# A change to a kernel

A Trainium2 kernel in Tile. Each change is traced through the code before it is run; then its result is given, and at the end why.

## The inputs

From the reference program:

~~~python
D_MODEL = 1024
BATCH = 1
SEQ = 512
DEPTH = 2
GRID_W = 64
CTX_LEN = 256
N_MIXERS = 3
Q_BLOCK = 128
ROPE_BASE = 10000.0
NORM_EPS = 1e-6
DIFF_DH = 64
DIFF_HEADS = D_MODEL // (2 * DIFF_DH)
GQA_DH = 128
GQA_HEADS = D_MODEL // GQA_DH
GQA_KV_HEADS = max(GQA_HEADS // 4, 1)
GQA_GROUP = GQA_HEADS // GQA_KV_HEADS
GLA_HEADS = 4
GLA_DK = D_MODEL // 2
GLA_DV = D_MODEL
GLA_DK_H = GLA_DK // GLA_HEADS
GLA_DV_H = GLA_DV // GLA_HEADS
GLA_GATE_RANK = 16
GLA_TAU = 16.0
GLA_CHUNK = 64
FFN_HIDDEN = ((8 * D_MODEL // 3 + 255) // 256) * 256
N_A = len(range(0, DEPTH, N_MIXERS))
N_B = len(range(1, DEPTH, N_MIXERS))
N_C = len(range(2, DEPTH, N_MIXERS))
kernel_name = 'hybrid_diff_gqa_gla_prefix_dit'
~~~

The reference program's inputs, by name, type and shape:

~~~text
x: float32 [1, 512, 1024]
c: float32 [1, 1024]
ctx: float32 [1, 256, 1024]
c_ctx: float32 [1024]
ada_w: float32 [2, 1024, 6144]
ada_b: float32 [2, 6144]
norm1_g: float32 [2, 1024]
norm2_g: float32 [2, 1024]
ffn_w_gu: float32 [2, 1024, 5632]
ffn_w_down: float32 [2, 2816, 1024]
diff_w_in: float32 [1, 1024, 3072]
diff_w_out: float32 [1, 1024, 1024]
diff_q_norm: float32 [1, 64]
diff_k_norm: float32 [1, 64]
diff_lambda_q1: float32 [1, 64]
diff_lambda_k1: float32 [1, 64]
diff_lambda_q2: float32 [1, 64]
diff_lambda_k2: float32 [1, 64]
diff_subln: float32 [1, 128]
gqa_w_in: float32 [1, 1024, 1536]
gqa_w_out: float32 [1, 1024, 1024]
gqa_q_norm: float32 [1, 128]
gqa_k_norm: float32 [1, 128]
gla_w_in: float32 [0, 1024, 3072]
gla_gate_w1_fwd: float32 [0, 1024, 16]
gla_gate_w2_fwd: float32 [0, 16, 512]
gla_gate_b_fwd: float32 [0, 512]
gla_gate_w1_bwd: float32 [0, 1024, 16]
gla_gate_w2_bwd: float32 [0, 16, 512]
gla_gate_b_bwd: float32 [0, 512]
gla_out_norm: float32 [0, 256]
gla_w_out: float32 [0, 1024, 1024]
~~~

## The kernel

This version passes the check below. Parts that the changes do not touch are left out, as marked.

~~~python
import math
from contextlib import ExitStack, nullcontext
import concourse.bass as bass
import concourse.tile as tile
from concourse import mybir
from concourse.masks import make_identity
from concourse._compat import with_exitstack
F32 = mybir.dt.float32
F32R = mybir.dt.float32r
I32 = mybir.dt.int32
AF = mybir.ActivationFunctionType
ALU = mybir.AluOpType
AX = mybir.AxisListType
PSUM = bass.MemoryType.PSUM
P = 128
D = 1024
KC = D // P
SEQ = 512
CTX = 256
T = SEQ + CTX
NLAT = SEQ // P
NTB = T // P
HID = 2816
NHC = HID // P
# ... lines 25 to 29 left out
DIFF_DH = 64
DIFF_HEADS = D // (2 * DIFF_DH)
GQA_DH = 128
GQA_HEADS = D // GQA_DH
GQA_KV = max(GQA_HEADS // 4, 1)
GQA_GROUP = GQA_HEADS // GQA_KV
# ... lines 36 to 44 left out
):
    nc = tc.nc
    V, S, G, PE = nc.vector, nc.scalar, nc.gpsimd, nc.tensor
    def dma(dst, src, pin=False):
        d = nc.sync.dma_start(dst, src)
        if pin:
            tc.keep_in_program_order(d)
    const = ctx.enter_context(tc.tile_pool(name="const", bufs=1))
    rawp = ctx.enter_context(tc.tile_pool(name="rawp", bufs=3))
    small = ctx.enter_context(tc.tile_pool(name="small", bufs=3))
    adap = ctx.enter_context(tc.tile_pool(name="adap", bufs=2))
    psum = {
        name: ctx.enter_context(tc.tile_pool(name=f"ps{name}", bufs=2, space=PSUM, reuse_waits="tile"))
        for name in "SPT"
    }
    def raw_tile(name, k, n):
        t = rawp.tile([P, 2048], F32, tag="raw", name=name)
        return t[:, : k * n].rearrange("p (k n) -> p k n", k=k)
    def ps2(name):
        return psum["S"].tile([P, 2, 512], F32, tag="psS", name=name)
    def psb(name, pool="P"):
        return psum[pool].tile([P, 512], F32, tag=f"ps{pool}", name=name)
    pools = {}
    def slab(tag, dt, name, k=1):
        pool, bufs = pools[tag]
        t = pool.tile([P, 2048], dt, tag=tag, name=name, bufs=bufs)
        return t if k == 1 else t.rearrange("p (k n) -> p k n", k=k)
# ... lines 72 to 83 left out
    def mm3(ps, lhi, llo, rhi, rlo, start, stop):
        PE.matmul(ps, lhi, rhi, start=start, stop=False)
        PE.matmul(ps, lhi, rlo, start=False, stop=False)
        PE.matmul(ps, llo, rhi, start=False, stop=stop)
# ... lines 88 to 90 left out
        V.scalar_tensor_tensor(r, m, 1.5, r, op0=ALU.add, op1=ALU.mult)
    def rstd_start(ss, n, width, name):
        m = small.tile([P, width], F32, tag=f"m{width}", name=f"m_{name}")
        r = small.tile([P, width], F32, tag=f"r{width}", name=f"r_{name}")
        V.tensor_scalar(m, ss, 1.0 / n, EPS, op0=ALU.mult, op1=ALU.add)
        S.activation(r, m, AF.Ln)
        S.activation(r, r, AF.Exp, scale=-0.5)
# ... lines 98 to 102 left out
    def x_src(tb):
        return x_in[0, tb * P : (tb + 1) * P, :] if tb < NLAT else ctx_in[0, (tb - NLAT) * P : (tb - NLAT + 1) * P, :]
    class Part:
        def __init__(self, tiles, c0=0, n=None):
            self.tiles, self.cols, self.per = tiles, slice(c0, None if n is None else c0 + n), KC // len(tiles)
        def k(self, k, cols=None):
            return self.tiles[k // self.per][:, k % self.per, cols or self.cols]
        def q(self, q):
            k0 = 4 * q % self.per
            return self.tiles[4 * q // self.per][:, k0 : k0 + 4, self.cols]
    class Act:
        def __init__(self, pfx, lat, cx=None):
            self.t = {}
            self.t[0] = [Part([slab(t, F32R, f"{pfx}lat{h}{q}", 4) for q, t in enumerate(ts)]) for h, ts in zip("hl", lat)]
            if cx:
                self.t[1] = [Part([slab(t, F32R, f"{pfx}ctx{h}", KC)]) for h, t in zip("hl", cx)]
# ... lines 119 to 128 stand in the diff
    ap_e = ape_es.enter_context(tc.tile_pool(name="ape", bufs=1, reuse_waits="tile"))
    ap_v = ape_es.enter_context(tc.tile_pool(name="apv", bufs=1, reuse_waits="tile"))
    es = ExitStack()
    npool = es.enter_context(tc.tile_pool(name="np0", bufs=2, reuse_waits="tile"))
    tb_order = [4, 5, 0, 1, 2, 3]
    xt0 = {tb: npool.tile([P, D], F32, tag="xt", name=f"xt{tb}") for tb in tb_order[:2]}
    R_C, R_CC, R_SUB = 0, 8, 16
    rows_c = npool.tile([P, P], F32, tag="rowsc", name="rows_c", bufs=1)
    dma(rows_c[0:8, :], c_in.rearrange("o (k p) -> (o k) p", p=P))
    dma(rows_c[8:16, :], cctx_in.rearrange("(k p) -> k p", p=P))
    dma(rows_c[16:17, :], subln)
    for tb in tb_order[:2]:
        dma(xt0[tb], x_src(tb))
# ... lines 142 to 151 left out
    ps = psb("ps_rowsc", "T")
# ... lines 153 to 155 left out
    cond = const.tile([P, KC, 32], F32, name="cond")
# ... lines 157 to 167 left out
    def gate_load(which):
        g = slab("gate", F32, f"gate0{which}", 2)
        for s in range(2):
            dma(g[:, s, :], grow0[which, s].partition_broadcast(P))
        gates[0, which] = g
    def ada_gate(j):
        ev = ada_mm(0, j, "P")
        row = adap.tile([P, 512], F32, tag="adaev", name=f"adarow0_{j}")
        dma(row[0:2, :], ada_b[0, j * 512 : j * 512 + 512].partition_broadcast(2))
        ps = psb(f"ps_adag0_{j}")
# ... lines 178 to 180 left out
    def ada_steps(l, j, cs, pool, tag, accs):
        accs += [pool.tile([P, 512], F32, tag=tag, name=f"adacc{l}_{j}_{s}") for s in cs]
        for half in range(2):
# ... lines 184 to 193 left out
    def ada_acc(*args):
        accs = []
        for _ in ada_steps(*args, accs):
            pass
        return accs
    def ada_cols(l, j, accs):
        n = len(accs)
        ps = psb(f"ps_adac{l}_{j}")
        for i in range(4):
            for x, acc in enumerate(accs):
                PE.matmul(ps[:, i * n + x : i * n + x + 1], acc[:, i * P : (i + 1) * P], ones_m[:, 0:1], start=True, stop=True)
        b0 = R_B + l * 48 + 4 * j
        V.scalar_tensor_tensor(
            mod[l][:, 4 * j : 4 * j + 4, :n], ps[:, : 4 * n].rearrange("p (i s) -> p i s", i=4), float(P),
            cols[:, b0 : b0 + 4].unsqueeze(2).to_broadcast([P, 4, n]), op0=ALU.mult, op1=ALU.add)
        if j in (3, 9):
            ada_scale(l, j // 6, ns=n)
    def ada_row(l, j, dst, acc):
        row = adap.tile([P, 512], F32, tag="adaev", name=f"adarow{l}_{j}")
        dma(row[0:1, :], ada_b[l : l + 1, j * 512 : j * 512 + 512])
        ps = psb(f"ps_adar{l}_{j}")
        PE.matmul(ps[0:1, :], ones_m[:, 0:1], acc, start=True, stop=True)
        V.scalar_tensor_tensor(row[0:1, :], ps[0:1, :], float(P), row[0:1, :], op0=ALU.mult, op1=ALU.add)
        dma(dst, row[0:1, :])
    def ada_mm(l, j, bank, wp=()):
        ps = psb(f"ps_ada{l}_{j}", bank)
        for half in range(2):
            if half in wp:
                w = npool.tile([P, 4, 512], F32, tag="aw", name=f"adaw{l}_{j}_{half}", bufs=4)
# ... lines 223 to 230 left out
        ev = adap.tile([P, 512], F32, tag="adaev", name=f"adaev{l}_{j}")
        (S.copy if bank == "P" else V.tensor_copy)(ev, ps)
        return ev
    def ada_chunk(l, j, ev=None, bank="P", wp=()):
        if ev is None:
            ev = ada_mm(l, j, bank, wp)
# ... lines 237 to 243 left out
    def ada_scale(l, which, k0=0, nk=KC, ns=2):
# ... lines 245 to 253 left out
        S.activation(xs, xt, AF.Square, accum_out=ss)
        r = rstd_act(ss, D, 1, f"n{nm}")
        V.tensor_scalar(xs, xt, r, None, op0=ALU.mult)
        return xs
    def norm_t(xs, tb, l, which, banks=None):
# ... lines 259 to 264 left out
                pt = psb(nm, "T") if q or l + which == 2 else ps2(nm)[:, 0, :]
# ... lines 266 to 269 left out
    last_v, last_s, last_m = [None], [None], [None]
    def norm_mod(xs, src, tb, l, which, nv=4):
# ... lines 272 to 284 left out
    def norm_m(xs, src, tb, l, which, hi, lo, nv=4):
# ... lines 286 to 290 left out
    def norm_b(xs, tb, l, which, hi, lo, banks=None):
        norm_m(xs, norm_t(xs, tb, l, which, banks), tb, l, which, hi, lo)
    class Forms:
        def __init__(self, l, halves, tiles):
            self.l, self.halves, self.tiles, self.ht, self.late = l, halves, tiles, {}, []
        def put(self, name, j, src, eng):
            if name not in self.tiles:
                self.late.append((name, j, src, eng))
                return
            t, cs = self.tiles[name], slice(j * P, j * P + P)
            S.copy(t[:, 0, :, cs], src)
            last_v[0] = eng.tensor_sub(t[:, 1, :, cs], src, t[:, 0, :, cs])
        def rest(self, tiles):
            self.tiles.update(tiles)
            for a in sorted(self.late, key=lambda a: a[0]):
                self.put(*a)
        def done(self, xs, tb, banks=None):
            ht = norm_mod(xs, norm_t(xs, tb, self.l, 1, banks), tb, self.l, 1)
            half = 0 if tb in self.halves[0] else 1
            j = self.halves[half].index(tb)
            lo, hi = ht[:, 0:4, :], ht[:, 4:8, :]
            self.ht[half, j] = (lo, hi)
            if half == 0:
                self.put("b11", j, lo, V)
                self.put("b21", j, hi, G)
            else:
                b11, b21 = self.ht[0, j]
                self.put("b22", j, hi, G)
                V.tensor_sub(b11, lo, b11)
                self.put("t1", j, b11, V)
                V.tensor_sub(lo, hi, lo)
                V.tensor_sub(hi, hi, b11)
                self.put("t2", j, hi, G)
                V.tensor_sub(b21, b21, hi)
                self.put("t3", j, lo, V)
                self.put("t4", j, b21, G)
# ... lines 327 to 334 left out
    def o_acc(wt, act, ch, tb, ks, nm):
        ah, al = act.blk(tb)
        ps = psb(f"pso{nm}{ch}{tb}")
# ... lines 338 to 341 left out
    def out_proj(wt, tags, xt, act, tbs, w_dram, g, nm, after, part):
        for ch in range(2):
            if (ch, 0) not in wt:
                o_weights(wt, tags, w_dram, nm, ch)
            for tb in tbs if ch else [t for t in tbs if t not in part] + list(part):
# ... lines 347 to 349 left out
                cs = slice(ch * 512, ch * 512 + 512)
                tmp = xtp.tile([P, 512], F32, tag="xtmp", name=f"xo{nm}{ch}{tb}")
# ... lines 352 to 359 left out
    def ffn(l, xt, act, tbs, g, tags, mid, before, extra, after):
# ... lines 361 to 364 left out
        def down(pi, acts, wd, tbs=tbs):
            for tb in tbs:
                s = 0 if tb < NLAT else 1
                ts_ = slice(tb * P, (tb + 1) * P)
                for ch in range(2):
                    cs = slice(ch * 512, ch * 512 + 512)
# ... lines 371 to 374 left out
                    tmp = xtp.tile([P, 512], F32, tag="xtmp", name=f"xd{l}_{pi}_{tb}_{ch}")
# ... lines 376 to 379 left out
        sil = None
# ... lines 381 to 393 left out
        def load(hc):
            if hc < NHC:
                w = wraw[hc] = raw_tile(f"gu{l}_{hc}", KC, 256)
                for u in range(2):
                    c0 = u * HID + hc * P
                    dma(w[:, :, u * P : u * P + P], w_gu[l, :, c0 : c0 + P].rearrange("(k p) n -> p k n", p=P))
                if hc % PIECE == 0:
                    wraw[hc, "d"] = raw_tile(f"wd{l}_{hc}", PIECE, D)
                    dma(wraw[hc, "d"], w_down[l, hc * P : (hc + PIECE) * P, :].rearrange("(k p) n -> p k n", p=P))
        st = {}
# ... lines 404 to 408 left out
            return whi, wlo, ps2(f"psgu{nm}"), psb(f"psgc{nm}", "T") if ncx else None
# ... lines 410 to 419 left out
        def early(hc, segs):
# ... lines 421 to 423 left out
            half = [[(0, slice(i, i + 256))] for i in range(0, SEQ, 256)]
# ... lines 425 to 434 left out
        for pi, piece in enumerate(pieces):
            for ci, hc in enumerate(piece):
# ... lines 437 to 453 left out
                if sil is None:
                    sil = slab(tags["sil"], F32, f"sil{l}", 2)
# ... lines 456 to 459 left out
                if ci == 0:
                    if tags["a"] is None:
                        aa = slab(tags["al"], F32R, f"a{l}_{pi}", 4)
                        acts = [[aa[:, x * 2 + c, :] for c in range(2)] for x in range(2)]
                    else:
                        acts = []
                        for x in "hl":
                            t = slab(tags["a"] if x == "h" else tags["al"], F32R, f"a{x}{l}_{pi}")
                            acts.append([t[:, c * width : c * width + width] for c in range(2)])
                    wd = [slab("w", F32R, f"d{x}{l}_{pi}", 2) for x in "hl"]
                S.copy(acts[0][ci], sl)
                if hc == NHC - 1 and l + 1 < DEPTH:
                    tc.keep_in_program_order(S.preload_act_table_set("natural_log_exp_and_others"))
                last_v[0] = V.tensor_sub(acts[1][ci], sl, acts[0][ci])
                with tc.issue_after(last_s[0].ins) if pi == 1 else nullcontext():
                    split(wd[0][:, ci, :], wd[1][:, ci, :], wr[:, ci, :])
                if pending is not None:
                    if before is not None:
                        before()
                        before = None
                    cut = len(tbs) - (2 if pi == len(pieces) - 1 else 0)
                    if ci == 0:
                        down(*pending, tbs[:cut])
                    elif cut < len(tbs):
                        down(*pending, tbs[cut:])
            pending = (pi, acts, wd)
        down(*pending)
    RHS = {1: "b11", 2: "b21", 3: "b22", 4: "t4", 5: "t1", 6: "t2", 7: "t3"}
    PLEAD = 7
    def product_order():
        o = [(0, 1), (0, 2), (1, 1), (1, 2), None, (2, 1), (2, 2), (0, 5), (0, 6), (0, 3), (0, 7), (1, 5), (0, 4), (1, 6), (1, 3), (1, 7)]
        o += [(1, 4), (2, 5), (2, 6), (2, 3), (2, 7)]
# ... lines 492 to 498 stand in the diff
        def load(hc):
            if hc < NHC and hc not in raw:
                w = raw[hc] = raw_tile(f"gu{l}_{hc}", KC, 256)
                for u in range(2):
                    c0 = u * HID + hc * P
                    dma(w[:, :, u * P : u * P + P], w_gu[l, :, c0 : c0 + P].rearrange("(k p) n -> p k n", p=P))
        def prep(hc, n):
            w = raw[hc]
            r11, r12, r21, r22 = [w[:, k : k + 4, u : u + P] for u in (0, P) for k in (0, 4)]
            s1 = st_tile(hc)
            if n == 5:
                adds[0].tensor_add(s1, r21, r22)
                adds[1].tensor_sub(r21, r11, r21)
            elif n == 6:
                adds[2].tensor_sub(r11, s1, r11)
# ... lines 514 to 520 stand in the diff
            S.copy(t[:, 0], src)
            (G if n == 4 else V).tensor_sub(t[:, 1], src, t[:, 0])
            if n == 4:
                load(hc + 3)
        def put(hc, half, src):
            dma(a_dram[hc, :, half, :], src)
        preps = [e for e in order if e]
        nprep, puts = 0, []
        for hc in range(3):
            load(hc)
        for i, e in enumerate(order):
            if e is None:
                mid()
                continue
            hc, n = e
            while nprep <= min(i + PLEAD, len(preps) - 1):
                prep(*preps[nprep])
                nprep += 1
            while puts and puts[0][0] <= i - 2:
                put(*puts.pop(0)[1:])
# ... lines 541 to 547 stand in the diff
            w, x = wform.pop((hc, n)), F.tiles[RHS[n]]
            for k in range(4):
                for a_, b_ in ((0, 0), (0, 1), (1, 0)):
                    last_m[0] = PE.matmul(
# ... lines 552 to 558 stand in the diff
                V.tensor_add(g1, ps, c1)
                S.activation(g1, g1, AF.Silu)
            elif n == 5:
                S.copy(c5, ps)
            elif n == 6:
                S.copy(c2, ps)
            elif n == 3:
                V.tensor_add(g2, ps, c2)
                S.activation(g2, g2, AF.Silu)
            elif n == 7:
                V.tensor_add(u2, ps, c5)
                last_v[0] = V.tensor_mul(g2, g2, u2)
                puts.append((i, hc, 1, g2))
# ... lines 572 to 607 stand in the diff
                if b == "S":
                    t = ps2(f"psd{l}_{tb}")
                    ps[tb] = [t[:, 0, :], t[:, 1, :]]
                else:
                    ps[tb] = [psb(f"psd{l}_{tb}_{ch}", b) for ch in range(2)]
# ... lines 613 to 638 stand in the diff
        for kh in range(2):
            w = raw_tile(f"dw{h}_{kh}", 4, 384)
            for i in range(3):
                dma(
                    w[:, :, i * P : (i + 1) * P],
                    dw_in[0, kh * 512 : kh * 512 + 512, i * D + h * P : i * D + h * P + P].rearrange("(k p) n -> p k n", p=P))
            wtile[h, "raw", kh] = w
    def d_split(h, kq):
        w = wtile[h, "raw", kq // 2][:, 2 * (kq % 2) : 2 * (kq % 2) + 2, :]
        hi = apw.tile([P, 2, 384], F32R, tag="dwh", name=f"dwh{h}_{kq}", bufs=WBUF)
        lo = apw.tile([P, 2, 384], F32R, tag="dwl", name=f"dwl{h}_{kq}", bufs=WBUF)
        S.copy(hi, w)
        for k in range(2):
            (V if h == 1 or h == 0 and k == 0 else G).tensor_sub(lo[:, k, :], w[:, k, :], hi[:, k, :])
        wtile[h, kq] = (hi, lo)
    ctab = ap_e.tile([P, 2, NTB, DIFF_DH], F32, name="ctab")
    stab = ap_e.tile([P, 2, NLAT, DIFF_DH], F32, name="stab")
    g64 = npool.tile([P, 2, DIFF_DH], F32, tag="g64", name="g64", bufs=1)
    def load_rows():
        rows = npool.tile([P, P], F32, tag="rowsn", name="rows_n", bufs=1)
        dma(rows[0:16, :], norm1_g.rearrange("l (k p) -> (l k) p", p=P))
        dma(rows[16:32, :], norm2_g.rearrange("l (k p) -> (l k) p", p=P))
        dma(rows[32:128, :], ada_b.rearrange("l (k p) -> (l k) p", p=P))
        ps = psb("ps_rows", "T")
# ... lines 663 to 672 left out
        V.reduce_sum(lsum, lprod, axis=AX.X)
        S.activation(lsum, lsum, AF.Exp)
        V.tensor_sub(lam, lsum[:, 0:1], lsum[:, 1:2])
        V.tensor_scalar(lam, lam, LAMBDA_INIT, None, op0=ALU.add)
# ... lines 677 to 693 left out
    def prep(tb):
        xs = norm_a(npool.tile([P, D], F32, tag="xs", name=f"xs{tb}"), xt0[tb], tb, 0, 0)
        pt = norm_t(xs, tb, 0, 0)
        xk = xt0[tb].rearrange("p (q k n) -> p q k n", q=2, n=P)
        V.tensor_copy(xk[:, 0], pt[0])
        S.copy(xk[:, 1], pt[1])
    for tb in tb_order[:2]:
# ... lines 701 to 712 left out
    ev0 = ada_mm(0, 0, "T", (0, 1))
    load_rows()
    ada_chunk(0, 0, ev=ev0, bank="T")
# ... lines 716 to 720 left out
    for tb in tb_order[:2]:
# ... lines 722 to 725 left out
    for tb in tb_order[:2]:
# ... lines 727 to 729 left out
        for e, tb in enumerate(tbs_):
            xt0[tb] = x2[:, e, :]
    for tb in tb_order[2:]:
# ... lines 733 to 735 left out
    for tb in tb_order[2:]:
        hi, lo = h0.blk(tb)
        if tb % 2 == 0:
            xsl = npool.tile([P, 2, D], F32, tag="aw", name=f"xs{tb}", bufs=4)
        xs = xsl[:, tb % 2, :]
        norm_b(norm_a(xs, xt0[tb], tb, 0, 0), tb, 0, 0, hi, lo)
    es.close()
    dram = ctx.enter_context(tc.tile_pool(name="dram", bufs=1, space=bass.MemoryType.DRAM))
# ... lines 744 to 746 left out
    ap = es.enter_context(tc.tile_pool(name="ap", bufs=1, reuse_waits="tile"))
    gates = {}
    grow0 = dram.tile([2, 2, D], F32, name="grow0")
    grow = dram.tile([2, D], F32, name="grow")
# ... lines 751 to 754 left out
    def mk_ada1(j):
        acc = lambda: ada_acc(1, j, (0, 1) if j < 4 else (0,), adap, "adaev")
        if j // 2 % 3 == 2:
            dst = grow[j // 6 : j // 6 + 1, (j % 2) * 512 : (j % 2) * 512 + 512]
            return acc, lambda accs: ada_row(1, j, dst, accs[0])
        return acc, lambda accs: ada_cols(1, j, accs)
    NB = NTB
    ktile, qtile, vtile, dst, pst, ot = {}, {}, {}, {}, {}, {}
    def d_proj(h, bi):
        tb = tb_order[bi]
        ah, al = h0.blk(tb)
        ps = psb(f"psp{h}_{tb}", "P")
# ... lines 767 to 776 left out
    def d_norm(h, bi):
        tb = tb_order[bi]
        qk = dst[h, bi]
        t1 = ap_e.tile([P, 4, DIFF_DH], F32, tag="t1", name=f"t1_{h}_{tb}", bufs=3)
        ss = small.tile([P, 4], F32, tag="ss4", name=f"ss4_{h}_{tb}")
        S.activation(t1, qk, AF.Square)
        V.reduce_sum(ss, t1, axis=AX.X)
        m_, r = rstd_start(ss, DIFF_DH, 4, f"qk{h}_{tb}")
        dst[h, bi] = (qk, t1, m_, r)
    def d_rope(h, bi):
        tb = tb_order[bi]
        qk, t1, m_, r = dst[h, bi]
# ... lines 789 to 793 left out
        if tb < NLAT:
            t2 = ap_e.tile([P, 4, DIFF_DH], F32, tag="t2", name=f"t2_{h}_{tb}")
            v5 = lambda t: t.rearrange("p g (a h q) -> p g a h q", a=2, h=2)
            for i in range(2):
                gs = slice(2 * i, 2 * i + 2)
                st = stab[:, i, tb].rearrange("p (a h q) -> p a h q", a=2, h=2)
# ... lines 800 to 805 left out
    def d_dup(h, bi):
        tb = tb_order[bi]
        t1 = dst[h, bi]
# ... lines 809 to 815 left out
        tb = tb_order[bi]
        khl, qd = dst.pop((h, bi))
        pk = psb(f"pkq{h}_{tb}", "T")
# ... lines 819 to 831 left out
        tb = tb_order[bi]
# ... lines 833 to 836 left out
                ps = psum["S"].tile([P, 2, 512], F32, tag="psS", name=f"pS{h}_{tb}_{m_}")
# ... lines 838 to 843 left out
            ps = psum["S"].tile([P, 2, 512], F32, tag="psS", name=f"pS{h}_{tb}")
# ... lines 845 to 850 left out
        tb = tb_order[bi]
# ... lines 852 to 870 left out
                ap.tile([P, NTB, 2 * P], F32R, tag=f"aT{x}", name=f"aT{x}{h}_{bi}") for x in "hl"]
# ... lines 872 to 877 left out
        po = psb(f"po{h}_{bi}", "T")
# ... lines 879 to 892 left out
        pm = psum["S"].tile([P, 2, 512], F32, tag="psS", name=f"pm{h}")
# ... lines 894 to 900 left out
        S.activation(sq, mt, AF.Ln, scale=-2.0)
        S.activation(sq, sq, AF.Exp, scale=-0.5)
# ... lines 903 to 909 left out
        V.scalar_tensor_tensor(sq, mt, 1.5, sq, op0=ALU.add, op1=ALU.mult)
        V.scalar_tensor_tensor(o, o, sub_col, sq, op0=ALU.mult, op1=ALU.mult)
# ... lines 912 to 925 left out
    def transpose_probs(a, nk, hi, lo, nm, banks="TT"):
# ... lines 927 to 938 left out
    oT = None
    NSLOT = DIFF_HEADS * NB
    LEAD = NB + 1
    if True:
        for n in range(-LEAD, NSLOT + NB + 3):
# ... lines 944 to 972 left out
            if m < NSLOT:
                d_proj(hm, bm)
            if bi == 5 and 1 <= h <= DIFF_HEADS:
                o_mean(h - 1)
            if bm == 5 and hm + 1 < DIFF_HEADS and n < NSLOT:
                d_split(hm + 1, 3)
            if 0 <= m - 2 < NSLOT:
# ... lines 980 to 988 stand in the diff
    o_weights(wt, wtags, dw_out[0], "0", 0)
    for j in range(6, 10):
        ada0(j)
    for j in (4, 5, 10, 11):
        ada_gate(j)
    for h0_ in range(0, NSPILL, 2):
        w = raw_tile(f"ol{h0_}", 2, T)
        for h in (h0_, h0_ + 1):
            dma(w[:, h - h0_, :], o_spill[h])
        for h in (h0_, h0_ + 1):
            for s, sl in ((0, slice(0, SEQ)), (1, slice(SEQ, T))):
                hi, lo = oT.t[s]
# ... lines 1001 to 1014 stand in the diff
        t = slab("xc" if pr[0] == 4 else "x", F32, f"x{pr[0]}", 2)
# ... lines 1016 to 1022 stand in the diff
            if tb is not None:
                nq.append((tb, norm_a(xslot(tb), xt[tb], tb, l, which)))
            while len(nq) > (0 if flush else lag) and (flush or tb != hold):
                b, xs = nq.pop(0)
                finish(xs, b)
        return after
    def slots(tags, nm, ring=False):
        free = []
        def slot(tb):
            while tags and (ring or not free):
                t = slab(tags.pop(0), F32, f"xs{nm}_{len(tags)}", 2)
                free.extend([t[:, 0, :], t[:, 1, :]])
            free.append(free.pop(0))
            return free[-1] if ring else free.pop()
# ... lines 1037 to 1058 stand in the diff
    if True:
        def norm_rope(ps, nh, tb, i, nm, also=None):
            if not temps:
                t_ = raw_tile("gtemp", 1, 2048)[:, 0, :]
                temps.extend(t_[:, i * 512 : i * 512 + 512].rearrange("p (h d) -> p h d", h=4) for i in range(4))
            q, t1 = [t[:, :nh, :] for t in temps[:2]]
            temps[:] = temps[2:] + temps[:2]
            ss = small.tile([P, nh], F32, tag=f"gss{nh}", name=f"gss{nm}")
            S.copy(q, ps.rearrange("p (h d) -> p h d", h=nh))
            if also:
                split_psum(*also)
            S.activation(t1, q, AF.Square)
            V.reduce_sum(ss, t1, axis=AX.X)
            m_, r = rstd_start(ss, GQA_DH, nh, f"g{nm}")
            if tb < NLAT:
                t2 = xtp.tile([P, 512], F32, tag="xtmp", name=f"gu{nm}").rearrange("p (h d) -> p h d", h=4)[:, :nh, :]
                v5 = lambda t: t.rearrange("p g (a h q) -> p g a h q", a=2, h=2)
                st = gst[:, i, tb, :].rearrange("p (a h q) -> p a h q", a=2, h=2)
                for a in range(2):
                    for hf in range(2):
                        G.tensor_mul(
                            v5(t2)[:, :, a, hf, :], v5(q)[:, :, a, 1 - hf, :],
                            st[:, a, hf, :].unsqueeze(1).to_broadcast([P, nh, GQA_DH // 4]))
# ... lines 1082 to 1086 left out
            if tb < NLAT:
                for h in range(nh):
                    V.scalar_tensor_tensor(
                        t1[:, h, :], t2[:, h, :], r[:, h : h + 1], t1[:, h, :], op0=ALU.mult, op1=ALU.add)
            return t1
        def g_weights(c0, nm, tags):
            wt = []
            for kh in range(2):
                w = raw_tile(f"gw{nm}{kh}", 4, 512)
                dma(w, gw_in[0, kh * 512 : kh * 512 + 512, c0 : c0 + 512].rearrange("(k p) n -> p k n", p=P))
                hi, lo = [slab(tags[kh], F32R, f"gw{x}{nm}{kh}", 4) for x in "hl"]
                for k in range(4):
                    split(hi[:, k, :], lo[:, k, :], w[:, k, :])
                    wt.append((hi[:, k, :], lo[:, k, :]))
            return wt
        def g_proj(wt, tb, nm):
            ah, al = h1.blk(tb)
            ps = psb(f"psg{nm}{tb}", "P")
            for k in range(KC):
                hi, lo = wt[k]
                mm3(ps, ah.k(k), al.k(k), hi, lo, k == 0, k == KC - 1)
            return ps
        def tr(t_, nh, dsts, nm):
            pt = psb(f"pt{nm}", "T")
            for h in range(nh):
# ... lines 1112 to 1118 stand in the diff
        rt = rt[:, :1024].rearrange("p (c t d) -> p c t d", c=2, t=NLAT)
        dma(rt, rope128)
        for i, v in enumerate((gq_norm, gk_norm)):
            dma(g128[:, i, :], v[0].partition_broadcast(P))
        V.tensor_scalar(g128[:, 0, :], g128[:, 0, :], GQA_DH ** -0.5, None, op0=ALU.mult)
        for i in range(2):
            gb = g128[:, i, :].unsqueeze(1).to_broadcast([P, NLAT, GQA_DH])
            V.tensor_mul(gct[:, i], rt[:, 0], gb)
            for hf in range(2):
# ... lines 1128 to 1130 left out
                V.tensor_mul(
                    d_[:, :, :, hf, :], s_[:, :, :, hf, :],
                    g_[:, :, 1 - hf, :].unsqueeze(1).to_broadcast([P, NLAT, 2, GQA_DH // 4]))
        def g_step(pc, tb, pend):
                ps = g_proj(wt, tb, pc)
                if pend is not None:
                    tr(*pend)
                ts_ = slice(tb * P, (tb + 1) * P)
                if pc == "kv":
                    k_ = norm_rope(ps[:, :256], GQA_KV, tb, 1, f"k{tb}", (vv[0][:, tb, :], vv[1][:, tb, :], ps[:, 256:512]))
                    return (k_, GQA_KV, [t[:, :, ts_] for t in kT], f"k{tb}")
                else:
                    q_ = norm_rope(ps, 4, tb, 0, f"q{pc}{tb}")
                    return (q_, 4, [t[:, :, ts_] for t in qT[pc]], f"q{pc}{tb}")
# ... lines 1145 to 1151 stand in the diff
                    pend = g_step(pc, tb, pend)
    pbuf = []
# ... lines 1154 to 1160 stand in the diff
        gst_, pends = {}, []
        tr_at = {2: 0, 3: 1, 5: 2, 7: 3}
        for n in range(NU + LAG):
            h, tb = divmod(n, NLAT)
            if n in tr_at:
                tr(*pends[tr_at[n]])
            if n < NLAT:
                pends.append(g_step(1, n, pend if n == 0 else None))
            if n < NU:
                kv = h // GQA_GROUP
                ts_ = slice(tb * P, (tb + 1) * P)
                ps = psum["S"].tile([P, 2, 512], F32, tag="psS", name=f"pgS{h}_{tb}")
                for o, ks in ((ps[:, 0, :], slice(0, SEQ)), (ps[:, 1, :CTX], slice(SEQ, T))):
                    mm3(o, qT[h // 4][0][:, h % 4, ts_], qT[h // 4][1][:, h % 4, ts_], kT[0][:, kv, ks], kT[1][:, kv, ks], True, True)
                gst_[n] = [ps.rearrange("p a n -> p (a n)")[:, :T]]
            todo = []
# ... lines 1177 to 1183 stand in the diff
                p, l_ = softmax_exp([pbuf[n % 4]], gst_[n], T, f"g{n}")
            finish_lo(todo)
            if n < NU:
                rl = small.tile([P, 1], F32, tag="rl1", name=f"rlg{n}")
                V.reciprocal(rl, l_)
                G.tensor_scalar(p[0], p[0], rl, 0.0, op0=ALU.mult, op1=ALU.add)
                gst_[n] = p[0]
            if n - LAG >= 0 and tb2 % 2 == 1:
                kv = h2_ // GQA_GROUP
                po = psb(f"pgo{n}", "P")
                vs = slice(kv * P, kv * P + P)
                for kb in range(NTB):
                    mm3(po[:, :256], vv[0][:, kb, vs], vv[1][:, kb, vs], aT[0][:, kb, :], aT[1][:, kb, :], kb == 0, kb == NTB - 1)
                os_ = slice((tb2 - 1) * P, (tb2 + 1) * P)
                split_psum(oT1.t[0][0].k(h2_, os_), oT1.t[0][1].k(h2_, os_), po[:, :256])
            if n == NLAT + 2:
                g = slab("gate", F32, "gate1", 2)
# ... lines 1201 to 1226 stand in the diff
    row = np.repeat(np.arange(rows), GRID_W)
    col = np.tile(np.arange(GRID_W), rows)
    half = head_dim // 2
    inv = (ROPE_BASE ** (-np.arange(0, half, 2, dtype=np.float32) / np.float32(half))).astype(np.float32)
    ang = []
    for pos in (row, col):
        a = pos.astype(np.float32)[:, None] * inv[None, :]
# ... lines 1234 to 1237 left out
    return np.ascontiguousarray(tab.reshape(2, NLAT, P, head_dim).transpose(2, 0, 1, 3))
_INS = [
    "x", "c", "ctx", "c_ctx", "ada_w", "ada_b", "norm1_g", "norm2_g", "ffn_w_gu", "ffn_w_down",
# ... lines 1241 to 1243 left out
def kernel(**inputs):
# ... lines 1245 to 1250 left out
    vals += [("rope64", _rope_tables(DIFF_DH)), ("rope128", _rope_tables(GQA_DH))]
    for name, a in vals:
        arrays[f"in_{name}_dram"] = a
        args.append(nc.dram_tensor(f"in_{name}_dram", a.shape, mybir.dt.from_np(a.dtype), kind="ExternalInput").ap())
    args.append(nc.dram_tensor("out_0_dram", (1, SEQ, D), F32, kind="ExternalOutput").ap())
# ... lines 1256 to 1259 left out
~~~

## The check

Each version is built for the chip and then run in the instruction-level simulator with its race detector on. The run must end, and the outputs must be finite and agree with the reference within bounds. A version can fail by a data race, a semaphore race, a deadlock, NaN or inf, wrong values, a read of memory that it has not written, or a refusal by the build. The simulator fills memory that was never written with NaN and refuses most reads of bytes that still belong to an earlier tile. Tile gives a tile its slot at its first write; tiles of one tag take their slots in the order in which the code first writes them, while other ready work may be reordered; a deadlock over slots is found when the kernel is built. The race detector takes semaphore waits and drains, with what follows from them, as order. Queue order serves between TensorE's matmuls and transposes, except in the row-tile case below; on another engine it does not order a compute instruction's write after an earlier compute instruction's read, whatever the distance. It also counts as data races, when nothing orders them, two engines on one PSUM bank and 32-partition quadrant, reads included; two matmuls from different row tiles of one tiling mode into one bank and quadrant; and two Pool instructions in which different Q7 cores both read or both write the same 16 partitions, the cores being counted from each operand's start partition. A wait on an engine's compute instruction covers its earlier compute instructions. Most reads of SBUF or PSUM bytes last written under another tensor's name are refused, padding included.

## Change 1, to the kernel above

~~~diff
--- before.py
+++ after.py
@@ -119,10 +119,17 @@
         def blk(self, tb):
             s, o = (0, tb) if tb < NLAT else (1, tb - NLAT)
             return [Part(t.tiles, o * P, P) for t in self.t[s]]
-    h0p = ctx.enter_context(tc.tile_pool(name="h0p", bufs=1, side="right", reuse_waits="tile"))
-    for t_ in "cde":
-        pools[t_] = (h0p, 2)
-    h0 = Act("h0", ("dd", "ee"), "cc")
+    h0_es = ExitStack()
+    h0p = h0_es.enter_context(tc.tile_pool(name="h0p", bufs=2, side="right", reuse_waits="tile"))
+    class Act0(Act):
+        def __init__(self, pfx):
+            self.t = {0: [], 1: []}
+            for x in "hl":
+                t = h0p.tile([P, KC * T], F32R, tag="h", name=f"{pfx}{x}")
+                lat_ = t[:, : KC * SEQ].rearrange("p (k n) -> p k n", k=KC)
+                self.t[0].append(Part([lat_[:, :4], lat_[:, 4:]]))
+                self.t[1].append(Part([t[:, KC * SEQ :].rearrange("p (k n) -> p k n", k=KC)]))
+    h0 = Act0("h0")
     apw_es = ExitStack()
     apw = apw_es.enter_context(tc.tile_pool(name="apw", bufs=1, side="right", reuse_waits="tile"))
     ape_es = ExitStack()
@@ -492,7 +499,7 @@
         for h in range(3, NHC):
             o += [(h, 1), (h - 1, 4), (h, 2), (h, 5), (h, 6), (h, 3), (h, 7)]
         return o + [(NHC - 1, 4)]
-    def ffn_up(l, F, ev_tile, st_tile, a_dram, adds, mid):
+    def ffn_up(l, F, ev_tile, st_tile, a_dram, adds, mid, step, own):
         th = len(F.halves[0]) * P
         order = product_order()
         raw, wq, wform, ev, psA, psC = {}, [], {}, {}, {}, {}
@@ -514,7 +521,10 @@
             elif n == 3:
                 adds[3].tensor_sub(r12, r12, r11)
             src = {1: r11, 2: r12, 5: s1, 6: r11, 3: r12, 7: r21, 4: r22}[n]
-            if not wq:
+            t = own(hc, n)
+            if t is not None:
+                wq.append(t.rearrange("p (x k n) -> p x k n", x=2, k=4))
+            elif not wq:
                 t = slab("w", F32R, f"wf{l}_{hc}_{n}", 2).rearrange("p a (x k n) -> p a x k n", x=2, k=4)
                 wq.extend([t[:, 0], t[:, 1]])
             t = wform[hc, n] = wq.pop(0)
@@ -541,7 +551,6 @@
             if n == 1:
                 t = [psb(f"psu{l}_{hc}{x}") for x in "ab"] if hc == 2 else ps2(f"psu{l}_{hc}")
                 psA[hc] = t if hc == 2 else [t[:, 0, :], t[:, 1, :]]
-                ev[hc] = ev_tile(hc)
             if n == 5:
                 psC[hc] = psb(f"psc{l}_{hc}", "T")
             ps = {2: lambda: psA[hc][1], 3: lambda: psC[hc], 5: lambda: psC[hc]}.get(n, lambda: psA[hc][0])()[:, :th]
@@ -552,7 +561,9 @@
                         ps, w[:, a_, k, :], x[:, b_, k, :],
                         start=(n in (1, 2, 5) and k == 0 and a_ + b_ == 0),
                         stop=(k == 3 and a_ == 1), skip_group_check=n in (3, 4, 6, 7))
-            c1, c2, c5, g1, g2, u2 = [ev[hc][:, e * th : e * th + th] for e in range(6)]
+            for e_ in {1: (0,), 2: (3,), 5: (2,), 6: (1,), 3: (4,), 7: (5,), 4: ()}[n]:
+                ev[hc, e_] = ev_tile(hc, e_)
+            c1, c2, c5, g1, g2, u2 = [ev.get((hc, e_)) for e_ in range(6)]
             if n == 1:
                 S.copy(c1, ps)
             elif n == 2:
@@ -572,36 +583,49 @@
             else:
                 last_v[0] = V.tensor_mul(g1, g1, ps)
                 puts.append((i, hc, 0, g1))
+            step(i)
         for a in puts:
             put(*a[1:])
         if l + 1 < DEPTH:
             tc.keep_in_program_order(S.preload_act_table_set("natural_log_exp_and_others"))
-    def ffn_down(l, xt, halves, g, a_dram, a_tile, banks, lo_eng, step, after):
+    def ffn_down(l, xt, halves, g, a_dram, a_tile, banks, lo_eng, after):
         th = len(halves[0]) * P
+        seq = [(half, k) for half in range(2) for k in range(NHC)]
+        raws, aw, ww = {}, {}, {}
+        def load(i):
+            if i >= len(seq):
+                return
+            half, k = seq[i]
+            if k % 4 == 0:
+                n = min(4, NHC - k)
+                r = raws["a", half, k] = raw_tile(f"ar{l}_{half}_{k}", 4, th)[:, :n]
+                dma(r, a_dram[k : k + n, :, half, :].rearrange("k p n -> p k n"))
+            if k % 2 == 0:
+                r = raws["w", half, k] = raw_tile(f"wd{l}_{half}_{k}", 2, D)
+                dma(r, w_down[l, k * P : (k + 2) * P, :].rearrange("(k p) n -> p k n", p=P))
+        def prep(i):
+            if i >= len(seq):
+                return
+            half, k = seq[i]
+            if k % 4 == 0:
+                r = raws.pop(("a", half, k))
+                n = r.shape[1]
+                t = a_tile(half * ((NHC + 3) // 4) + k // 4).rearrange("p (x k n) -> p x k n", x=2, k=4)
+                S.copy(t[:, 0, :n], r)
+                V.tensor_sub(t[:, 1, :n], r, t[:, 0, :n])
+                for e in range(n):
+                    aw[half, k + e] = (t[:, 0, e], t[:, 1, e])
+            r = raws["w", half, k - k % 2][:, k % 2]
+            t = slab("w", F32R, f"wd{l}_{half}_{k}x", 2)
+            S.copy(t[:, 0], r)
+            lo_eng.tensor_sub(t[:, 1], r, t[:, 0])
+            ww[half, k] = (t[:, 0], t[:, 1])
+        PREP, LOAD, TAIL = 3, 5, 2
+        for i in range(LOAD):
+            load(i)
+        for i in range(PREP):
+            prep(i)
         for half, tbs in enumerate(halves):
-            items, aw, ww = [], {}, {}
-            def prep(k):
-                if k >= NHC:
-                    return
-                if k % 4 == 0:
-                    n = min(4, NHC - k)
-                    r = raw_tile(f"ar{l}_{half}_{k}", 4, th)[:, :n]
-                    dma(r, a_dram[k : k + n, :, half, :].rearrange("k p n -> p k n"))
-                    t = a_tile(half, k).rearrange("p (x k n) -> p x k n", x=2, k=4)
-                    S.copy(t[:, 0, :n], r)
-                    V.tensor_sub(t[:, 1, :n], r, t[:, 0, :n])
-                    for e in range(n):
-                        aw[k + e] = (t[:, 0, e], t[:, 1, e])
-                if k % 2 == 0:
-                    r = raw_tile(f"wd{l}_{half}_{k}", 2, D)
-                    dma(r, w_down[l, k * P : (k + 2) * P, :].rearrange("(k p) n -> p k n", p=P))
-                    ww["raw"] = r
-                t = slab("w", F32R, f"wd{l}_{half}_{k}x", 2)
-                S.copy(t[:, 0], ww["raw"][:, k % 2])
-                lo_eng.tensor_sub(t[:, 1], ww["raw"][:, k % 2], t[:, 0])
-                ww[k] = (t[:, 0], t[:, 1])
-            for k in range(3):
-                prep(k)
             ps = {}
             for j, tb in enumerate(tbs):
                 b = banks[half][j]
@@ -613,26 +637,28 @@
             def mms(k, tb, ch):
                 j = tbs.index(tb)
                 ts_, cs = slice(j * P, j * P + P), slice(ch * 512, ch * 512 + 512)
-                mm3(ps[tb][ch], aw[k][0][:, ts_], aw[k][1][:, ts_], ww[k][0][:, cs], ww[k][1][:, cs], k == 0, k == NHC - 1)
-            def out(tb, ch):
-                s = 0 if tb < NLAT else 1
-                cs = slice(ch * 512, ch * 512 + 512)
-                tmp = xtp.tile([P, 512], F32, tag="xtmp", name=f"xd{l}_{tb}_{ch}")
-                V.tensor_mul(tmp, ps[tb][ch], gates[g][:, s, cs])
-                last_v[0] = V.tensor_add(xt[tb][:, cs], xt[tb][:, cs], tmp)
-                after(tb, ch)
-            TAIL = 2
+                a, w = aw[half, k], ww[half, k]
+                mm3(ps[tb][ch], a[0][:, ts_], a[1][:, ts_], w[0][:, cs], w[1][:, cs], k == 0, k == NHC - 1)
             for k in range(NHC - TAIL):
-                prep(k + 3)
+                load(half * NHC + k + LOAD)
+                prep(half * NHC + k + PREP)
                 for tb in tbs:
                     for ch in range(2):
                         mms(k, tb, ch)
-                step(half, k)
+            for k in range(NHC - TAIL, NHC):
+                load(half * NHC + k + LOAD)
+            prep(half * NHC + NHC - TAIL + PREP)
             for tb in tbs:
                 for ch in range(2):
                     for k in range(NHC - TAIL, NHC):
                         mms(k, tb, ch)
-                    out(tb, ch)
+                    s = 0 if tb < NLAT else 1
+                    cs = slice(ch * 512, ch * 512 + 512)
+                    tmp = xtp.tile([P, 512], F32, tag="xtmp", name=f"xd{l}_{tb}_{ch}")
+                    V.tensor_mul(tmp, ps[tb][ch], gates[g][:, s, cs])
+                    last_v[0] = V.tensor_add(xt[tb][:, cs], xt[tb][:, cs], tmp)
+                    after(tb, ch)
+            prep(half * NHC + NHC - 1 + PREP)
     wtile = {}
     WBUF = 7
     def d_load(h):
@@ -980,9 +1006,12 @@
                 d_tr(*divmod(m - 2, NB))
             if m == NSLOT - 1:
                 apw_es.close()
-                oT = Act("oT0", ("dd", "ee"), "cc")
-    s2 = ctx.enter_context(tc.tile_pool(name="s2", bufs=1, side="right", reuse_waits="tile"))
-    pools.update(w=(s2, 4), f=(s2, 1))
+                oT = Act0("oT0")
+    s2_es = ExitStack()
+    s2 = s2_es.enter_context(tc.tile_pool(name="s2", bufs=1, side="right", reuse_waits="tile"))
+    pools.update(w=(s2, 4))
+    def half_slab(name, dt=F32):
+        return s2.tile([P, 1024], dt, tag="fa", name=name, bufs=2)
     es.close()
     ape_es.close()
     wt, wtags = {}, ("ww", "ww")
@@ -1001,14 +1030,18 @@
                 split(hi.k(h), lo.k(h), w[:, h - h0_, sl])
     NPAC = 4
     part = {}
-    pac = slab("f", F32, "pac", 4)
+    pac = [half_slab(f"pac{i}").rearrange("p (k n) -> p k n", k=2) for i in range(NPAC // 2)]
     for i, tb in enumerate(tb_order[:NPAC]):
         ps = o_acc(wt, oT, 0, tb, range(NSPILL), "0p")
-        part[tb] = pac[:, i, :]
+        part[tb] = pac[i // 2][:, i % 2, :]
         S.copy(part[tb], ps)
     xtp = ctx.enter_context(tc.tile_pool(name="xtp", bufs=2, reuse_waits="tile"))
     s3 = ctx.enter_context(tc.tile_pool(name="s3", bufs=1, reuse_waits="tile"))
-    pools.update(gate=(s3, 1), x=(s3, 2), l=(s3, 4), k=(s3, 2), xc=(s3, 1), g=(s3, 2))
+    pools.update(gate=(s3, 1), x=(s3, 2), xc=(s3, 1))
+    up_es, m_es = ExitStack(), ExitStack()
+    bfp = up_es.enter_context(tc.tile_pool(name="bfp", bufs=1, reuse_waits="tile"))
+    eva = up_es.enter_context(tc.tile_pool(name="eva", bufs=2, reuse_waits="tile"))
+    mp = m_es.enter_context(tc.tile_pool(name="mp", bufs=3, reuse_waits="tile"))
     gate_load(0)
     xt = {}
     for pr in ((4, 5), (0, 1), (2, 3)):
@@ -1016,7 +1049,6 @@
         for e, tb in enumerate(pr):
             xt[tb] = t[:, e, :]
             dma(xt[tb], x_src(tb))
-    h2 = Act("h2", ("ll", "ll"), "kk")
     def mk_after(l, which, xslot, finish, lag, hold=None):
         nq = []
         def after(tb, flush=False):
@@ -1037,22 +1069,79 @@
         return slot
     def finish_to(l, which, act):
         return lambda xs, tb: norm_b(xs, tb, l, which, *act.blk(tb))
-    after = mk_after(0, 1, slots(["g", "f"], "01", True), finish_to(0, 1, h2), 1, NLAT - 1)
+    HALVES = ([4, 5, 0], [1, 2, 3])
+    TH = 3 * P
+    form_view = lambda t: t.rearrange("p (x k n) -> p x k n", x=2, k=4)
+    F0 = Forms(0, HALVES, {
+        n: form_view(bfp.tile([P, 8 * TH], F32R, tag=n, name=f"hf0{n}", bufs=1)) for n in ("b11", "b21", "b22")})
+    after = mk_after(0, 1, lambda tb: mp.tile([P, D], F32, tag="m", name=f"xs01{tb}") if tb in HALVES[0] else half_slab(f"xs01{tb}"), lambda xs, tb: F0.done(xs, tb), 1, NLAT - 1)
     out_proj(wt, wtags, xt, oT, tb_order, dw_out[0], gates[0, 0], "0", after, part)
+    tt = [h0p.tile([P, KC * T], F32R, tag="h", name=f"tf{i}") for i in range(2)]
+    F0.rest({n: form_view(tt[i // 2][:, i % 2 * 8 * TH : i % 2 * 8 * TH + 8 * TH]) for i, n in enumerate(("t1", "t2", "t3", "t4"))})
     lat = list(range(NLAT))
-    h1 = []
-    def after0(tb, ch):
-        if ch == 0:
-            return
-        if not h1:
-            h1.append(Act("h1", ("ll", "ll"), "kk"))
-            h1.append(mk_after(1, 0, slots(["w", "f"], "10", True), finish_to(1, 0, h1[0]), 1))
-        h1[1](tb)
-    tags0 = dict(gu="cd", a="g", al="e", sil="f")
-    ffn(0, xt, h2, tb_order, (0, 1), tags0, lambda: after(None, True), lambda: gate_load(1), [mk_ada1(j) for j in (0, 1, 2, 3, 6, 7, 8, 9, 4, 5, 10, 11)], after0)
-    h1[1](None, True)
-    h1 = h1[0]
-    kT = [slab("e", F32R, f"kT{x}")[:, : GQA_KV * T].rearrange("p (k n) -> p k n", k=GQA_KV) for x in "hl"]
+    def ada_work(js):
+        for j in js:
+            cs = (0, 1) if j < 4 else (0,)
+            accs = [adap.tile([P, 512], F32, tag="adaev", name=f"adacc1_{j}_{s}") for s in cs]
+            for k0 in range(0, KC, 2):
+                w = half_slab(f"adw{j}_{k0}").rearrange("p (k n) -> p k n", k=2)
+                dma(w, ada_w[1, k0 * P : (k0 + 2) * P, j * 512 : j * 512 + 512].rearrange("(k p) n -> p k n", p=P))
+                yield
+                with tc.issue_after(last_v[0].ins):
+                    for k in range(2):
+                        for s, acc in zip(cs, accs):
+                            c = cond[:, k0 + k, s : s + 1]
+                            if k0 + k == 0:
+                                V.tensor_scalar(acc, w[:, k, :], c, None, op0=ALU.mult)
+                            else:
+                                V.scalar_tensor_tensor(acc, w[:, k, :], c, acc, op0=ALU.mult, op1=ALU.add)
+            yield
+            with tc.issue_after(last_m[0].ins):
+                if j // 2 % 3 == 2:
+                    ada_row(1, j, grow[j // 6 : j // 6 + 1, (j % 2) * 512 : (j % 2) * 512 + 512], accs[0])
+                else:
+                    ada_cols(1, j, accs)
+    ada_it = ada_work((0, 1, 2, 3, 6, 7, 8, 9, 4, 5, 10, 11))
+    ada_n = [0]
+    def ada_step(i):
+        while ada_n[0] < (i - 14) // 2:
+            ada_n[0] += 1
+            next(ada_it, None)
+    a0 = dram.tile([NHC, P, 2, TH], F32, name="a0")
+    def mid0():
+        after(None, True)
+        m_es.close()
+        gate_load(1)
+        evb.append(up_es.enter_context(tc.tile_pool(name="evb", bufs=2, reuse_waits="tile")))
+    evb = []
+    st0 = eva.tile([P, 2, 4, P], F32, tag="st", name="st0", bufs=1)
+    def ev0(hc, e):
+        n = ("c1", "c2", "c5", "g1", "g2", "u2")[e]
+        return (eva if e in (0, 3) else evb[0]).tile([P, TH], F32, tag=n, name=f"{n}0_{hc}", bufs=3 if n == "g1" else 2)
+    ffn_up(
+        0, F0, ev0, lambda hc: st0[:, hc % 2], a0, (G, G, G, G), mid0, ada_step,
+        lambda hc, n: eva.tile([P, 8 * P], F32R, tag="fw", name=f"wf0_{hc}_{n}", bufs=1) if hc == 0 and n == 1 else None)
+    for _ in ada_it:
+        pass
+    up_es.close()
+    a2t = h0p.tile([P, KC * T], F32R, tag="h", name="a2t")
+    s3b = ctx.enter_context(tc.tile_pool(name="s3b", bufs=1, reuse_waits="tile"))
+    pools.update(l=(s3b, 4), k=(s3b, 2), g=(s3b, 2))
+    h1 = Act("h1", ("ll", "ll"), "kk")
+    after = mk_after(
+        1, 0, slots(["g", "g"], "10", True),
+        lambda xs, tb: norm_b(xs, tb, 1, 0, *h1.blk(tb), banks="P" if tb in HALVES[0] else None), 1)
+    ffn_down(
+        0, xt, HALVES, (0, 1), a0, lambda i: a2t[:, i % 2 * 8 * TH : i % 2 * 8 * TH + 8 * TH],
+        (("S", "S", "P"), ("T", "S", "S")), G, lambda tb, ch: after(tb) if ch else None)
+    after(None, True)
+    s2_es.close()
+    h0_es.close()
+    cde = ctx.enter_context(tc.tile_pool(name="cde", bufs=1, side="right", reuse_waits="tile"))
+    pools.update({t_: (cde, 2) for t_ in "cde"})
+    s2b = ctx.enter_context(tc.tile_pool(name="s2b", bufs=1, side="right", reuse_waits="tile"))
+    pools.update(w=(s2b, 4), f=(s2b, 1))
+    kT = [slab("c", F32R, f"kT{x}")[:, : GQA_KV * T].rearrange("p (k n) -> p k n", k=GQA_KV) for x in "hl"]
     vv = [slab("g", F32R, f"vv{x}")[:, : GQA_KV * T].rearrange("p (t n) -> p t n", t=NTB) for x in "hl"]
     qT = {}
     temps = []
@@ -1112,7 +1201,7 @@
                 PE.transpose(pt[:, h * P : (h + 1) * P], t_[:, h, :], ident)
             split_psum(dsts[0], dsts[1], pt[:, : nh * P].rearrange("p (h n) -> p h n", n=P))
         pend = None
-        wt = g_weights(GQA_HEADS * GQA_DH, "kv", "cd")
+        wt = g_weights(GQA_HEADS * GQA_DH, "kv", "ed")
         gct, gst = [t.rearrange("p (i t d) -> p i t d", i=2, t=NLAT) for t in (lambda t: (t[:, :1024], t[:, 1024:]))(slab("gate", F32, "gtab"))]
         rt = raw_tile("rope128", 1, 2048)[:, 0, :]
         g128 = rt[:, 1024:1280].rearrange("p (i d) -> p i d", i=2)
@@ -1145,7 +1234,7 @@
         for tb in tb_order:
             pend = g_step("kv", tb, pend)
         for pc in range(2):
-            wt = g_weights(512 * pc, pc, ("ww", "cd")[pc])
+            wt = g_weights(512 * pc, pc, ("ww", "ed")[pc])
             qT[pc] = [slab("kw"[pc], F32R, f"qT{pc}{x}", 4) for x in "hl"]
             if pc == 0:
                 for tb in lat:
@@ -1154,7 +1243,7 @@
     for t_ in ("f", "xc"):
         pbuf += [t[:, :T] for t in (lambda t: (t[:, 0, :], t[:, 1, :]))(slab(t_, F32, f"p_{t_}", 2))]
     oT1 = Act("oT1", ("ll", "ll"))
-    wto, wtags = {}, ("dk", "wc")
+    wto, wtags = {}, ("dk", "we")
     LAG = 2
     NU = GQA_HEADS * NLAT
     if True:
@@ -1177,7 +1266,7 @@
             if n - LAG >= 0:
                 h2_, tb2 = divmod(n - LAG, NLAT)
                 if tb2 % 2 == 0:
-                    aT = [slab(t_, F32R, f"gaT{t_}{n}")[:, : NTB * 2 * P].rearrange("p (k n) -> p k n", k=NTB) for t_ in ("ww", "cc")[(n - LAG) // 2 % 2]]
+                    aT = [slab(t_, F32R, f"gaT{t_}{n}")[:, : NTB * 2 * P].rearrange("p (k n) -> p k n", k=NTB) for t_ in ("ww", "ee")[(n - LAG) // 2 % 2]]
                 qs = slice((tb2 % 2) * P, (tb2 % 2) * P + P)
                 todo = transpose_probs(gst_.pop(n - LAG), NTB, aT[0][:, :, qs], aT[1][:, :, qs], f"g{n}", "TT" if n % 2 else "TP")
             if n < NU:
@@ -1201,26 +1290,16 @@
                 for i in range(2):
                     dma(g[:, i, :], grow[i].partition_broadcast(P))
                     gates[1, i] = g[:, i : i + 1, :]
-    HALVES1 = ([0, 1], [2, 3])
-    TH1 = 2 * P
-    form1 = lambda n, t: slab(t, F32R, f"hf1{n}", 2).rearrange("p x (k n) -> p x k n", k=4)
-    F1 = Forms(1, HALVES1, {n: form1(n, t) for n, t in (("b11", "e"), ("b21", "e"), ("b22", "g"), ("t1", "g"), ("t2", "d"), ("t3", "d"), ("t4", "k"))})
-    after = mk_after(
-        1, 1, slots(["xc", "f"], "11"), lambda xs, tb: F1.done(xs, tb), 1, NLAT - 1)
+    h3 = Act("h3", ("dd", "cc"))
+    after = mk_after(1, 1, slots(["f", "xc"], "11", True), finish_to(1, 1, h3), 1, NLAT - 1)
     out_proj(wto, wtags, xt, oT1, lat, gw_out[0], gates[1, 0], "1", after, {})
-    st1 = slab("k", F32, "st1").rearrange("p (s k n) -> p s k n", s=4, k=4)
-    a1 = dram.tile([NHC, P, 2, TH1], F32, name="a1")
-    ffn_up(
-        1, F1, lambda hc: slab("l", F32, f"ev1_{hc}"), lambda hc: st1[:, hc % 4], a1, (G, G, V, V),
-        lambda: after(None, True))
+    tags1 = dict(gu="gk", a=None, al="l", sil="l")
     def store(tb, ch):
         last = tb == NLAT - 1
         if ch or last:
             cs = slice(ch * 512 if last else 0, ch * 512 + 512)
             dma(out[0, tb * P : (tb + 1) * P, cs], xt[tb][:, cs])
-    ffn_down(
-        1, xt, HALVES1, (1, 1), a1, lambda half, k: slab("l", F32R, f"a21_{half}_{k}"),
-        (("S", "S"), ("P", "T")), G, lambda half, k: None, store)
+    ffn(1, xt, h3, lat, (1, 1), tags1, lambda: after(None, True), None, [], store)
 def _rope_tables(head_dim):
     import numpy as np
     rows = SEQ // GRID_W
~~~

### Trace

1. The diff in order.
- `h0p`: tags c, d, e become tag `h`, two slots of KC*T fp32; `Act0` views them.
- `ffn_up` gains `step` and `own`; `ev_tile(hc, e_)` makes one tile per product value.
- `ffn_down`: load, prep and matmul are split into LOAD=5, PREP=3, TAIL=2 across both halves.
- `oT0` becomes `Act0`; `s2` swaps `f` for `fa` (two slots of [P,1024]); `pac` is in `fa`.
- Pools `bfp`, `eva`, `mp` and later `evb` and `s3b`; layer 0 now uses `Forms`, `ffn_up`, `ffn_down`, with halves [4,5,0] and [1,2,3].
- `ada_work` is a generator stepped from `ffn_up`.
- `cde` and `s2b` follow; tags c and e are exchanged in layer 1; layer 1 goes back to `ffn` with `h3`.

2. Space on the right. `h0p`: 8*768*4 = 24576 bytes, times 2 = 49152, equal to six slabs of 8192. `s2`: 4*8192 + 2*4096 = 40960, equal to the old five slabs. `apw` is closed before `s2` opens. No growth.

3. Space on the left. The old l, k, g slabs took 8*8192 = 65536. Now `bfp` is 3*12288 = 36864. `eva` is c1 2*1536 = 3072, g1 3*1536 = 4608, st 4096, fw 4096: 15872. `mp` is 3*4096 = 12288. Sum 65024, below 65536. `evb` replaces `mp` with c2, c5, g2, u2 at 2*1536 each = 12288, the same size. The pools close in stack order: `mp` is on top when `m_es` closes. It fits.

4. Is `evb[0]` used before `mid0` fills it? Products before the `None` are (0,1), (0,2), (1,1), (1,2). They ask for e = 0 and e = 3, both sent to `eva`. The first other one, (0,5), comes after `mid()`. Closed.

5. Do the evacuation slots turn over? g1 has 3: hc 0, 1, 2 are first written at indices 1, 3, 6. The next is at (3,2), after (0,4) at index 12 and its put. c1 has 2: hc 2 at index 5 needs c1 of hc 0, last read at (0,2). c5 of hc 2 at index 17 needs c5 of hc 0, last read at (0,7), index 10. g2 of hc 0 is put at index 12 and hc 2 needs its slot at 19. Closed.

6. `fa` slots: do the xs tiles of half 1 circulate? pac0 and pac1 are read in ch 0 of `out_proj`. xs01 of tb 1 and 2 follow them, and tb 3 needs the slot of tb 1. The tb 1 tile is also read by late puts traced in `F0.rest`. Those need `tf` slots, freed by the `oT` matmuls, and these do not need xs of tb 3. Other ready work may be reordered, so no cycle is shown here. The late sources (b11, hi, lo, b21) are already at their final values when recorded. Closed.

7. Which norms remain for `mid0`? `mk_after(..., 1, NLAT - 1)` has lag 1, hold 3. On `after(2)` the queue is [1, 2] and 1 is popped. On `after(3)` it is [2, 3], and `tb != hold` is false, so nothing is popped. `after(None, True)` in `mid0` pops 2 and 3. Each calls `F0.done(xs, tb)`, with `banks=None`, and so `norm_t(xs, tb, 0, 1, None)`.

8. Which banks do these transposes take? The printed line is `pt = psb(nm, "T") if q or l + which == 2 else ps2(nm)[:, 0, :]`. The head of the branch is left out, but the optional `banks` argument is absent here. For the old use of `ffn_up`, l = 1 and which = 1 gave the sum 2, and T served both q. Now l = 0 and which = 1 give 1. With q = 0 the tile is `ps2`: tag `psS`, pool `S`, bufs=2.

9. Who holds `psS` at that point? In `ffn_up`, for n == 1, `t = [...] if hc == 2 else ps2(f"psu{l}_{hc}")`. psA[0] is first written at (0,1) and psA[1] at (1,1), both before `mid()`. These are the two slots. Is psA[0] finished by then? The map `{2: psA[hc][1], 3: psC, 5: psC}` sends n = 1, 6, 7, 4 to psA[0][0], and `start` is true only for n in 1, 2, 5. So (0,6) at index 8, (0,7) at 10 and (0,4) at 12 still accumulate into the tile, and it is read at (0,4). psA[1] is held until (1,4), index 16. The transpose of tb 2 with q = 0 is a third `psS` tile, first written after these two and waiting for one of them.

10. Can psA[0] be released without that transpose? (0,6) reads `F.tiles[RHS[6]]` = t2, `x[:, b_, k, :]`, all 384 columns. Half 1 is [1, 2, 3]: tb 2 writes columns 128:256 of t2 and tb 3 writes 256:384, by `self.put("t2", j, hi, G)` in `done`. Before that put, `done` subtracts b11 from `hi`, and b11 is made from `lo`, which comes from `norm_mod(xs, norm_t(...))` with q = 0, hence from the waiting transposes. (0,7) with t3 and (0,4) with t4 need the same blocks. psA[1] needs (1,6), which reads t2 too. The ring is: transpose of tb 2 → slot of psA[0] → product (0,6) → t2 block of tb 2 → the same transpose. Reordering cannot open it, since the reads are data dependencies.

11. Could an earlier first write of the transposes avoid it? Tiles of one tag are first written in code order, and `mid()` is traced at index 4, after (1,1) at index 2. PSUM offers no spare: S 2*2 banks, P 2, T 2 make the 8 banks the Trainium skill gives for PSUM. The third S tile has nowhere to go.

12. The remaining places. In `ffn_down` half 0 takes S, S, P and half 1 takes T, S, S. Norms of half-0 blocks use banks "P", with the P tile of that half finished in its tail; the half-1 norms use S and T late, as tiles drain. `a2t` is the third user of tag `h` and takes `tf0`, whose last reader is in `ffn_up`. `ada_work` writes `acc` at k = 0 before it accumulates. `h3` uses d and c, and the final `ffn` norms use T by the sum 2. No earlier fault appears.

13. Weighing: the ring in steps 9 and 10 holds on every schedule and would be found while slots are assigned. The only open point is the unseen head of the branch in `norm_t`; the printed expression gives S. The forecast is a slot deadlock at the build.

Verdict before the run: it deadlocks (chance of passing: 8 in 100).

### Result

The version deadlocked.

~~~text
DeadlockException: Deadlock detected!
Tile pt0120_6749 (needed by I-6750, InstMatmult from kernel.py::275) is waiting for a slot of tag 'psS' of pool 'psS' (bufs=2); all of that tag's slots are held by psu0_0_6679, psu0_1_6715.
Tile adw0_0_7049 (needed by I-7050, InstDMACopy from kernel.py::49) is waiting for a slot of tag 'fa' of pool 's2' (bufs=2); all of that tag's slots are held by xs012_6558, xs013_6622.
Tile gu0_4_6884 (needed by I-6885, InstDMACopy from kernel.py::49) is waiting for a slot of tag 'raw' of pool 'rawp' (bufs=3); all of that tag's slots are held by gu0_1_6649, gu0_2_6652, gu0_3_6823.
Tile wf0_1_3_6846 (needed by I-6847, InstTensorCopy from kernel.py::531) is waiting for a slot of tag 'w' of pool 's2' (bufs=4); all of that tag's slots are held by wf0_0_4_6820, wf0_0_6_6676, wf0_0_7_6712, wf0_2_2_6668.
If the tiles on a line above must be live at the same time, raise bufs= for their tag or give some of them another tag.
  line 1335, in kernel: with tile.TileContext(nc, schedule_with_timeline_sim=True) as tc:
~~~

## Trying a fix

Steps 8 to 10 found it: pt0120_6749 is the block-2 transpose, and psu0_0 and psu0_1 hold both psS slots. Sending both transposes of every which == 1 norm to T supplies the slot. A second fault, in ffn_down, is mended too; the forecast counts it.

~~~diff
--- before.py
+++ after.py
@@ -270,5 +270,5 @@
                 pt = psb(nm, banks)
             else:
-                pt = psb(nm, "T") if q or l + which == 2 else ps2(nm)[:, 0, :]
+                pt = psb(nm, "T") if q or which == 1 else ps2(nm)[:, 0, :]
             pts.append(pt.rearrange("p (k n) -> p k n", n=P))
             for k in range(4):
@@ -642,8 +642,8 @@
             for k in range(NHC - TAIL):
                 load(half * NHC + k + LOAD)
-                prep(half * NHC + k + PREP)
                 for tb in tbs:
                     for ch in range(2):
                         mms(k, tb, ch)
+                prep(half * NHC + k + PREP)
             for k in range(NHC - TAIL, NHC):
                 load(half * NHC + k + LOAD)
~~~

Both T slots are free at mid0, since psC starts at (0,5), so the transposes finish and fa, raw and w drain behind them. Hidden fault: at k = 19, prep(22) put group 6 into the a2t half that holds groups 0, 2 and 4 before mms(19) read group 4. Preparing after the matmuls keeps four w slabs. Space is unchanged. Left-out lines and other races remain the risk. Chance of passing: 77 in 100.

The patched version passed the check.

The build now assigns every slot and the check passes; the patched version was not run on a chip. The ring is cured. Given up: the q = 0 transposes of blocks 4, 5, 0 and 1, which are not in the ring, also leave S, and in `ffn_down` forms are prepared after the matmuls of the same k. T was used by earlier norms too, so "since psC starts at (0,5)" is only part of why it is free. The `prep` move answers a fault read from the code; no run tested it alone.

## Why change 1 failed

A slot is released only after its tile's last reader, so a callback inside a product loop must not ask for a slot of a tag when every slot of that tag is held by a tile that still needs the callback's results. This follows from the checker's slot rule and the printed product order. Before the change `ffn_up` ran only for layer 1, where `l + which == 2` chose `T` for both transposes.

The second rule: two views of the same part of one tile are the same bytes, and a matmul traced after an overwrite reads the new values. Tile orders the accesses as traced and does not restore the old data. Within a half, the other part of `a2t` protects the group in use; at the crossing the last group has only two entries, so the lead of three reaches past it. That comes from the code, not from a run.

On a chip. The build stops while the instructions are being ordered, so no program exists and nothing reaches a chip.

The trace in hindsight. Steps 8 to 10 decided it.

Step 12 has a false count: "`a2t` is the third user of tag `h`". The users are `h0`, `oT0`, the `tf` pair, then `a2t`: the fourth user and the seventh tile. That it takes the slot of `tf0` stands.

Step 12 also passed over `ffn_down` with "No earlier fault appears" and did not recount the `a2t` halves where half 0 meets half 1. By the code, `prep(22)` came before `mms(19, ...)` there and wrote over the group that it reads; the patched version has them the other way round.

Step 8 rested on the left-out head of the branch in `norm_t`; the message settles it. Step 6's doubt about `fa` is settled too: blocks 2 and 3 held both slots, so block 1's had been released. The byte sums 49152, 40960, 65024 and 12288 recount correctly.

To carry over. When a product loop moves to another layer, evaluate every bank choice that depends on the layer number, such as `l + which == 2`, at the new values. Then count the slots of that tag already held where the callback runs, and check whether the holders' remaining matmuls need the callback's results. Where a prefetch now crosses from one half to the next, recount its double buffer at the short last group.
